# A change to a kernel

A Trainium2 kernel in raw Bass. Each change is traced through the code before it is run; then its result is given, and at the end why.

## The inputs

From the reference program:

~~~python
D_MODEL = 1024
BATCH = 1
SEQ = 128
DEPTH = 2
DEC_BATCH = 1
DEC_SEQ = 256
PAST_LEN = 128
F32 = jnp.float32
GRID_W = 64
N_HEADS = 8
N_KV_HEADS = 2
GQA_GROUP = N_HEADS // N_KV_HEADS
HEAD_DIM = 128
ATTN_W = N_HEADS * HEAD_DIM
KV_W = N_KV_HEADS * HEAD_DIM
WINDOW = 128
Q_BLOCK = 128
BAND = Q_BLOCK + 2 * WINDOW
ROPE_BASE = 10000.0
ROPE_PAIRS_PER_AXIS = HEAD_DIM // 4
D_RNN = 1024
LRU_BLOCKS = 16
LRU_BW = D_RNN // LRU_BLOCKS
LRU_C = 8.0
CONV_W = 4
CONV_LEFT = 2
N_EXPERTS = 16
N_GROUPS = 4
EXPERTS_PER_GROUP = N_EXPERTS // N_GROUPS
TOP_K = 2
D_EXPERT = 512
N_ADA = 6
EPS = 1e-6
IN_SPLITS = [ATTN_W, ATTN_W + KV_W, ATTN_W + 2 * KV_W, ATTN_W + 2 * KV_W + D_RNN,
             ATTN_W + 2 * KV_W + 2 * D_RNN, ATTN_W + 2 * KV_W + 2 * D_RNN + D_MODEL]
IN_COLS = ATTN_W + 2 * KV_W + 2 * D_RNN + 2 * D_MODEL
kernel_name = "hybrid_dit_prefix_swa_rglru_moe_step"
~~~

The reference program's inputs, by name, type and shape:

~~~text
x_prompt: float32 [1, 128, 1024]
x_sample: float32 [1, 256, 1024]
cache_k: float32 [1, 2, 128, 2, 128]
cache_v: float32 [1, 2, 128, 2, 128]
state_h: float32 [1, 2, 2, 1024]
c: float32 [1, 1024]
c_ctx: float32 [1024]
norm1_g: float32 [2, 1024]
norm2_g: float32 [2, 1024]
w_ada: float32 [2, 1024, 6144]
b_ada: float32 [2, 6144]
w_in: float32 [2, 1024, 5632]
conv_w: float32 [2, 4, 1024]
conv_b: float32 [2, 1024]
lru_wa: float32 [2, 2, 16, 64, 64]
lru_ba: float32 [2, 2, 1024]
lru_wx: float32 [2, 2, 16, 64, 64]
lru_bx: float32 [2, 2, 1024]
lru_lambda: float32 [2, 2, 1024]
attn_sink: float32 [2, 8]
w_attn_proj: float32 [2, 1024, 1024]
w_rnn_proj: float32 [2, 1024, 1024]
w_out: float32 [2, 1024, 1024]
router_w: float32 [1024, 16]
router_b: float32 [16]
w_gate_up: float32 [2, 16, 1024, 1024]
w_down: float32 [2, 16, 512, 1024]
final_norm_g: float32 [1024]
~~~

## The kernel

This version passes the check below. Parts that the changes do not touch are left out, as marked.

~~~python
import math
from contextlib import ExitStack
import numpy as np
import concourse.bass as bass
from concourse import mybir
F32 = mybir.dt.float32
F32R = mybir.dt.float32r
BF16 = mybir.dt.bfloat16
U32 = mybir.dt.uint32
I32 = mybir.dt.int32
ALU = mybir.AluOpType
ACT = mybir.ActivationFunctionType
AX = mybir.AxisListType
P = 128
D = 1024
KT = D // P
DEPTH = 2
CTX, LAT = 128, 256
T = CTX + LAT
TT = T // P
HEADS, KVH, HD = 8, 2, 128
GRP = HEADS // KVH
SCALE = HD ** -0.5
LATK = LAT + P
NADA = 6
NE, NG, EG = 16, 4, 4
DE = 512
EPS = 1e-6
# ... lines 29 to 34 stand in the diff
MORE = (2 * T - 1) // CAP
BLOCKS = NE + MORE
EVEN = BLOCKS + BLOCKS % 2
SEG = 3
CW = CTX + SEG + LAT
# ... lines 40 to 45 left out
ADA_FIRST = range(4)
# ... lines 47 to 63 left out
SPOTS = 8
# ... lines 65 to 68 left out
def chunk_slots():
    last, slot_uses, spot_uses, out = [-1] * SPOTS, [0] * SLOTS, [0] * SPOTS, []
# ... lines 71 to 83 left out
SPLIT = [(kind, n) for kind in ("q", "xr", "gr", "ap", "rp", "wo") for n in range(KT)]
SPLIT_AT = {t: n for n, t in enumerate(SPLIT)}
# ... lines 86 to 89 left out
UNITS = [(h, b) for h in range(HEADS) for b in range(3)]
# ... lines 91 to 93 left out
def gemm_order():
    o = [(0, "ada", c) for c in ADA_START]
    for l in range(DEPTH):
# ... lines 97 to 112 left out
                o += [(l, "gate_a", i - KT), (l, "gate_x", i - KT)]
        for kind in ("ap", "rp", "wo"):
            for n in range(KT):
# ... lines 116 to 124 stand in the diff
    o += [(l, "kc", 0) for l in range(DEPTH)]
    for l in range(DEPTH):
        o += [(l, "mod", c) for c in range(4, 8)]
        for i in range(len(UNITS)):
            o.append((l, "pt", i))
            if i in (3, 7):
# ... lines 131 to 140 stand in the diff
def build(nc, x_prompt, x_sample, cache_k, cache_v, state_h, c, c_ctx, norm1_g, norm2_g, w_ada, b_ada,
          w_in, conv_w, conv_b, lru_wa, lru_ba, lru_wx, lru_bx, lru_lambda, attn_sink, w_attn_proj,
          w_rnn_proj, w_out, router_w, router_b, w_gate_up, w_down, final_norm_g,
          consts, y_prompt, y_sample, new_k, new_v, new_h):
    ctx = ExitStack()
    with ctx:
        sb_at = {}
        def sb(name, shape, dt=F32):
            sb_at[name] = nc.sbuf_base, shape
            return ctx.enter_context(nc.sbuf_tensor(name, shape, dt))
        def sb_r(name):
            base, shape = sb_at[name]
            return nc.alloc_sbuf_tensor_at(name + "_r", shape, F32R, offset=-(-base // 32) * 32)
        sems = {}
        def S(name):
            if name not in sems:
                sems[name] = ctx.enter_context(nc.semaphore(name))
            return sems[name]
        ring = sb("ring", [P, SLOTS, KT * CHUNK])
        xT = sb("xT", [P, KT, T])
        hT = sb("hT", [P, KT, T])
# ... lines 162 to 169 left out
        xc = sb("xc", [P, KT, CW])
# ... lines 171 to 175 left out
        ident, rotm, cosT, sinT = con[:, 0:128], con[:, 128:256], con[:, 256:512], con[:, 512:768]
        mask = [con[:, 768:896], con[:, 896:1024]]
        before = con[:, 1024:1152]
# ... lines 179 to 185 left out
        sel_e = con[:, 1193 + BLOCKS + CAP:1193 + BLOCKS + CAP + NE]
        ones = sb("ones", [P, P])
# ... lines 188 to 191 left out
        modT = sb("modT", [P, 48, 2])
        modA = sb("modA", [P, 4, KT, 2])
# ... lines 194 to 199 left out
        rs = hyb[:, 0:T]
        pr = sb("pr", [P, 2, LATK])
        pt = sb("pt", [P, 2, LATK])
        smx = sb("smx", [P, 2, 8])
        tmp = sb("tmp", [P, 7, CW])
# ... lines 205 to 210 left out
        rw = sb("rw", [P, KT, 32])
        rt = pt[:, :, :].rearrange("p i n -> p (i n)")[:, 0:14 * TT * NE].rearrange("p (i t e) -> p i t e", i=14, t=TT)
        rt4 = sb("rt4", [P, 10, TT * NG])
        rt1 = sb("rt1", [P, 4, TT])
# ... lines 215 to 220 stand in the diff
        gates = sb("gates", [P, 2, TT])
        posu = sb("posu", [P, 2, TT], U32)
        nrt = sb("nrt", [P, 4])
        nri = sb("nri", [1, 1 + MORE], I32)
        ids = sb("ids", [P, BLOCKS], U32)
# ... lines 226 to 228 left out
        grf = gr[:, :, :].rearrange("p k t -> p (k t)")
        gaf = ga[:, :, :].rearrange("p k t -> p (k t)")
        gbf = gb[:, :, :].rearrange("p k t -> p (k t)")
# ... lines 232 to 248 left out
        def place(name, after, past=0, dt=F32):
            base = -(-sb_at[after][0] // 32) * 32 + past
# ... lines 251 to 268 left out
        y_rows = gbf
        gain_row = nc.alloc_sbuf_tensor_at("gain_row", [P, D], F32, offset=-(-sb_at["kT"][0] // 32) * 32)
        row_sums = [rt4[:, i, 0:TT] for i in range(5)]
        vrow = gaf[:, 0:DEPTH * 2 * P].rearrange("p (l i n) -> p l i n", l=DEPTH, i=2)
# ... lines 273 to 281 stand in the diff
        G, TB, SB, OB = banks[0:3], banks[3:5], banks[5:7], banks[7]
# ... lines 283 to 288 stand in the diff
            return G[G_AT[g] % 3]
        def g_free(g):
            return S(f"gbank_read{G_AT[g] % 3}")
        def g_read(eng, g):
            eng.wait_ge(g_free(g), G_AT[g] // 3 + 1)
        def t_ready(eng, g):
            eng.wait_ge(S("tran_done"), T_AT[g] + 1)
            return TB[T_AT[g] % 2]
        def t_free(g):
            return S(f"tbank_read{T_AT[g] % 2}")
        def t_read(eng, g):
            eng.wait_ge(t_free(g), T_AT[g] // 2 + 1)
        def split_no(l, kind, n):
            return l * len(SPLIT) + SPLIT_AT[kind, n]
        def w_high_part(kind, n):
            at = SPLIT_AT[kind, n]
            return w_parts[at % PAIRS_OF_PARTS][0] if at < EARLY else late_high[at % LATE_HIGHS]
        def w_low_part(l, kind, n):
            at = SPLIT_AT[kind, n]
# ... lines 308 to 351 left out
        STREAM = [slice(0, CTX), slice(CTX, T)]
# ... lines 353 to 406 left out
        def _(pe):
            def g_take(g):
                n = G_AT[g]
                if n >= 3:
                    pe.wait_ge(S(f"gbank_read{n % 3}"), n // 3)
                return G[n % 3]
# ... lines 413 to 417 left out
            def run_on(bank, times, width=512):
                for _ in range(times):
                    pe.matmul(bank[:, 0:width], ident, con[:, 256:256 + width], start=True, stop=True)
# ... lines 421 to 442 left out
            def modulation(l, cc):
                s = weights(l, f"ada{cc}")
                bank = g_take((l, "ada", cc))
                for k in range(KT):
                    g = 32 * (k % 4)
                    mm = pe.matmul(bank[g:g + 32, :], cpad[:, k, :], slot_kn(s)[:, k, :],
                                   start=(k < 4), stop=(k >= 4), tile_position=(0, g))
                mm.then_inc(S("gemm_done"), 1)
            def mod_sum(l, cc):
                g_read(pe, (l, "ada", cc))
                bank = t_take((l, "mod", cc))
                for j in range(4):
                    mm = pe.matmul(bank[:, 2 * j:2 * j + 2], adap[:, cc % 2, j * P:(j + 1) * P], sumsel,
                                   start=(j == 0), stop=(j == 3), skip_group_check=True)
                mm.then_inc(S("tran_done"), 1)
# ... lines 458 to 486 left out
            def vectors_turned(l):
# ... lines 488 to 490 left out
                pe.transpose(bank[:, 128:192], vrow[0:64, l, 1, :], ident[0:64, 0:64]).then_inc(S("tran_done"), 1)
# ... lines 492 to 499 left out
            for l in range(DEPTH):
                bank = t_take((l, "kc", 0))
                for g in range(KVH):
                    mm = pe.transpose(bank[:, g * P:(g + 1) * P], kcache[:, l, g * P:(g + 1) * P], ident)
                mm.then_inc(S("tran_done"), 1)
            for l in range(DEPTH):
                sq_base = TT + l * 2 * KT
# ... lines 507 to 514 stand in the diff
                    pe.wait_ge(S("scaled_a"), l * KT)
                    for g in range(KVH):
                        product((l, "k", g), s, g, lambda k: xc[:, k, 0:T + 2], width=T + 2)
# ... lines 518 to 525 left out
                mm.then_inc(S("gemm_done"), 1)
# ... lines 527 to 591 left out
                for i in range(3 * KT):
# ... lines 593 to 605 left out
                    if i >= KT:
# ... lines 607 to 610 left out
                        for which, name in ((0, "gate_a"), (1, "gate_x")):
                            bank = g_take((l, name, n))
                            pe.matmul(bank[:, 0:CW], gatew[:, which, n % 2, :], xc[:, j, :],
                                      start=True, stop=True).then_inc(S("gemm_done"), 1)
# ... lines 615 to 620 stand in the diff
                    for n in range(KT):
                        if n == 0 and name == "rp":
                            pe.wait_ge(S("rnn_ready"), (l + 1) * KT)
                        if n == 0 and name == "wo":
                            pe.wait_ge(S("merged_ready"), (l + 1) * KT)
# ... lines 626 to 667 stand in the diff
                    for i in range(min(t + 1, TT)):
                        lhs = before_b if i == t else ones_b
# ... lines 670 to 676 stand in the diff
                    mm = pe.matmul(bank[0:CAP, 0:EVEN], hot_c[:, i, :], hot_b[:, i, :], start=(i == 0), stop=(i == 5))
                mm.then_inc(S("tran_done"), 1)
# ... lines 679 to 719 left out
                def xturn(e):
                    n = l * NE + e
                    pe.wait_ge(S(f"row_gathered{e % 2}"), 16 * (l * NE // 2 + e // 2 + 1))
                    if e == 0:
                        for b in range(2):
                            pe.wait_ge(S(f"tbank_read{b}"), len(range(b, T_AT[(l, "ids", 0)] + 1, 2)))
                    else:
                        pe.wait_ge(S("xgT_low"), n)
                    turn_rows(e, xg[e % 2], S("x_turned"), TB)
                def gu(e):
                    n = l * NE + e
                    pe.wait_ge(S("xgT_high"), n + 1)
                    if e == 0:
                        done = G_AT[(l, "logits", 0)]
                        for b in range(2):
                            pe.wait_ge(S(f"gbank_read{b}"), len(range(b, done + 1, 3)))
                    for q in range(4):
                        split_piece(f"gu{e}", G, by_k(xgT_high, KT), by_k(xgT_low, KT), q, 4,
                                    (S("xgT_low"), n + 1))
                def dn(e):
# ... lines 740 to 746 left out
                def aturn(e):
                    n = l * NE + e
                    pe.wait_ge(S("act_ready"), n + 1)
# ... lines 750 to 756 stand in the diff
                    gu(e)
                    if e + 1 < NE:
# ... lines 759 to 840 left out
        def _(ac):
            chain = [0]
            def link(ins):
                chain[0] += 1
                ins.then_inc(S("act_chain"), 1)
                ac.wait_ge(S("act_chain"), chain[0])
# ... lines 847 to 870 left out
            def ada_copy(l, cc):
                bank = g_ready(ac, (l, "ada", cc))
                n = l * 12 + cc
                if n >= 2:
                    m = n - 2
                    ac.wait_ge(S("tran_done"), T_AT[(m // 12, "mod", m % 12)] + 1)
                ac.activation(adap[:, cc % 2, :], bank[:, :], ACT.Copy).then_inc(g_free((l, "ada", cc)), 1)
# ... lines 878 to 885 left out
            ac.activation(sp[:, 1, :, :], sp[:, 0, :, :], ACT.Exp, scale=-1.0).then_inc(S("lam_exp"), 1)
            for l in range(DEPTH):
                def high_part(at):
# ... lines 889 to 891 left out
                    if at >= EARLY + LATE_HIGHS:
                        ac.wait_ge(S("gemm_done"), G_AT[(l, *SPLIT[at - LATE_HIGHS])] + 1)
                    elif at > EARLY:
                        ac.wait_ge(S("gemm_done"), G_AT[(l, "gb", KT - 1)] + 1)
                    elif PAIRS_OF_PARTS <= at < EARLY:
                        ac.wait_ge(S("gemm_done"), G_AT[(l, *SPLIT[at - PAIRS_OF_PARTS])] + 1)
                    elif l == 0:
# ... lines 899 to 916 stand in the diff
                    bank = g_ready(ac, g)
                    ac.activation(dst, bank[:, 0:width], ACT.Copy).then_inc(g_free(g), 1)
# ... lines 919 to 947 left out
                def exps(u):
# ... lines 949 to 955 left out
                    ac.activation(pr[:, u % 2, 0:w], SB[u % 2][:, 0:w], ACT.Exp, bias=smx[:, u % 2, 1:2],
                                  scale=SCALE, accum_out=smx[:, u % 2, 2:3])
# ... lines 958 to 1001 left out
                for i in range(3 * KT):
# ... lines 1003 to 1021 left out
                    else:
# ... lines 1023 to 1025 left out
                        ac.activation(dst[:, j, :], bank[:, 0:T], ACT.Tanh, scale=0.5).then_inc(g_free(g), 1)
# ... lines 1027 to 1031 left out
                    if i >= 1:
                        att_copy(i - 1)
                att_copy(23)
# ... lines 1035 to 1066 stand in the diff
                bank = t_ready(ac, (l, "state", 0))
                if l:
                    ac.wait_ge(S("state_stored"), 16 * l)
                ac.activation(hrow[:, :], bank[0:16, 0:P], ACT.Copy).then_inc(t_free((l, "state", 0)), 1)
                t_read(ac, (l, "state", 0))
                ac.dma_start(new_h[0, l].rearrange("d (k p) -> (d k) p", p=P), hrow[:, :]).then_inc(S("state_stored"), 16)
                def piece_high(name, q):
                    p = PIECE_AT[(l, f"{name}.{q}")]
                    u, use, _ = CHUNK_SLOT[CHUNK_AT[(l, f"{name}.{q}")]]
                    ac.wait_ge(S(f"piece_loaded{u}"), 16 * (use + 1))
                    if p >= HIGHS:
                        ac.wait_ge(S("piece_used"), p - HIGHS + 1)
                    ac.activation(highs[p % HIGHS], spots[u], ACT.Copy).then_inc(S("piece_high"), 1)
# ... lines 1080 to 1093 left out
                def copy_y(e):
                    n = l * NE + e
                    ac.wait_ge(S("piece_used"), PIECE_AT[(l, f"dn{e}.1")] + 1)
                    if n >= 2:
                        ac.wait_ge(S(f"y_stored{e % 2}"), 16 * (l * SENT // 2 + e // 2))
                    ac.activation(yo[e % 2].rearrange("p (i n) -> p i n", i=2), SB_pair, ACT.Copy).then_inc(S("y_copied"), 1)
                def store_y(e):
                    n = l * NE + e
                    ac.wait_ge(S("y_copied"), n + 1)
                    ac.dma_start(yd[e * CAP:(e + 1) * CAP, :], yo[e % 2][0:CAP, :]).then_inc(S(f"y_stored{e % 2}"), 16)
                def hold_y(i):
                    e = SENT + i
                    ac.wait_ge(S("piece_used"), PIECE_AT[(l, f"dn{e}.1")] + 1)
                    ac.wait_ge(S(f"y_stored{e % 2}"), 16 * (l + 1) * SENT // 2)
                    ac.activation(held_high[i].rearrange("p (i n) -> p i n", i=2), (SB_pair, G_pair)[i], ACT.Copy,
                                  scale=slot_gate[:, e:e + 1]).then_inc(S("y_copied"), 1)
# ... lines 1110 to 1117 stand in the diff
                        copy_act(e - 1)
                    if e < NE - 1:
                        piece_high(f"gu{e}", 3)
# ... lines 1121 to 1147 left out
                def one_more(b):
                    with ac.If(more > b):
                        ac.wait_ge(S(f"x_pe{l}"), b * 5 + 1)
                        for i in range(2):
                            ins = ac.activation(xgT[:, i * 4:(i + 1) * 4, 0:CAP],
# ... lines 1153 to 1199 left out
        def _(ve):
            chain = [0]
            def link(ins):
                chain[0] += 1
                ins.then_inc(S("dve_chain"), 1)
                ve.wait_ge(S("dve_chain"), chain[0])
                return ins
# ... lines 1207 to 1262 left out
            def mod_add(l, cc):
                bank = t_ready(ve, (l, "mod", cc))
                b = v_ada(l, cc * 4, cc * 4 + 4)
                pair = bank[:, 0:8].rearrange("p (j s) -> p j s", s=2)
                ve.tensor_tensor(modT[:, cc * 4:cc * 4 + 4, 0], pair[:, :, 0], b, ALU.add)
                ve.tensor_tensor(modT[:, cc * 4:cc * 4 + 4, 1], pair[:, :, 1], b, ALU.add)\
                    .then_inc(t_free((l, "mod", cc)), 1)
                kk = 4 * (cc % 2)
                m = modT[:, cc * 4:cc * 4 + 4, :]
                if cc // 2 in (1, 4):
                    t_read(ve, (l, "mod", cc))
                    g0 = 88 if cc // 2 == 1 else 96
                    g = vec[:, l, 0, g0 + kk:g0 + kk + 4]
                    for st in range(2):
                        link(ve.scalar_tensor_tensor(modA[:, cc // 8, kk:kk + 4, st], m[:, :, st], 1.0, g, ALU.add, ALU.mult))
                elif cc // 2 == 2:
                    t_read(ve, (l, "mod", cc))
                    link(ve.tensor_scalar(modA[:, 2, kk:kk + 4, :], m, 0.5, None, ALU.mult))
# ... lines 1281 to 1300 stand in the diff
                    mod_add(0, 1)
                    mod_add(0, 3)
                    ve.nop().then_inc(S("first_mods"), 1)
# ... lines 1304 to 1318 left out
                def key_out(g):
# ... lines 1320 to 1322 left out
                    for st in range(2):
                        ins = ve.tensor_scalar(kT[:, g, STREAM[st]], kT[:, g, STREAM[st]], shift_k[:, g, st:st + 1], None, ALU.add)
                        if st == 0:
                            link(ins)
                    ins.then_inc(g_free((l, "k", g)), 1)
# ... lines 1328 to 1335 stand in the diff
                    low_part(at)
                def rope(kind, i):
                    bank = g_ready(ve, (l, kind, i))
                    x = (kT if kind == "krot" else qT)[:, i, CTX:T]
                    turned = tmp[:, 6, 0:LAT]
                    ve.tensor_tensor(turned, bank[:, 0:LAT], sinT, ALU.mult).then_inc(g_free((l, kind, i)), 1)
# ... lines 1342 to 1344 left out
                    ve.nop().then_inc(S("rope_done"), 1)
                def conv(j):
# ... lines 1347 to 1349 left out
                    for i in range(1, 4):
                        ins = ve.scalar_tensor_tensor(xc[:, j, :], x[:, i:i + CW], v_conv(l, i, j), xc[:, j, :], ALU.mult, ALU.add)
# ... lines 1352 to 1461 left out
                for n in range(KT):
# ... lines 1463 to 1465 left out
                    ve.scalar_tensor_tensor(ga[:, n, :], ga[:, n, :], 1.0, bank[:, 0:T], ALU.add, ALU.mult)\
                        .then_inc(g_free((l, "ap", n)), 1)
                for n in range(KT):
# ... lines 1469 to 1471 left out
                    ve.scalar_tensor_tensor(gb[:, n, :], gb[:, n, :], 1.0, bank[:, 0:T], ALU.add, ALU.mult)\
                        .then_inc(g_free((l, "rp", n)), 1)
                    g_read(ve, (l, "rp", n))
                    link(ve.tensor_tensor(ga[:, n, :], ga[:, n, :], gb[:, n, :], ALU.add))
# ... lines 1476 to 1481 stand in the diff
                    bank = g_ready(ve, (l, "wo", n))
                    for st in range(2):
                        ins = ve.scalar_tensor_tensor(xT[:, n, STREAM[st]], bank[:, STREAM[st]], modA[:, 2, n, st:st + 1],
                                                      xT[:, n, STREAM[st]], ALU.mult, ALU.add)
                    ins.then_inc(g_free((l, "wo", n)), 1)
                    g_read(ve, (l, "wo", n))
# ... lines 1488 to 1498 stand in the diff
                link(ve.tensor_scalar(R(0), R(0), 1.0, None, ALU.add))
                link(ve.reciprocal(R(1), R(0)))
                link(ve.tensor_tensor(R(2), R(1), bc_e(rb[:, :]), ALU.add))
                quad = rt[:, 2, :, :].rearrange("p t (g i) -> p (t g) i", i=EG)
# ... lines 1503 to 1537 left out
                p2 = lambda i: rt2[:, i, :, :]
# ... lines 1539 to 1562 left out
                for k in range(2, T // CAP):
                    ins = ve.scalar_tensor_tensor(over, rank, float(CAP * k), over_, ALU.is_ge, ALU.add)
# ... lines 1565 to 1586 left out
                for pick in range(2):
                    ts = slice(pick * TT, (pick + 1) * TT)
                    ins = ve.tensor_tensor(hot_b[:, ts, :], same_b[:, ts, :], tok_of, ALU.mult)
                ins.then_inc(S("hot_ready"), 1)
# ... lines 1591 to 1600 stand in the diff
                        link(ve.tensor_scalar(e_tmp[0:1, :], e_upto[0:1, :], float(b), None, ALU.is_le))
                        link(ve.tensor_reduce(nrt[0:1, 0:1], e_tmp[0:1, :], AX.X, ALU.add))
                        link(ve.tensor_scalar(nri[0:1, 1 + b:2 + b], nrt[0:1, 0:1], float(NE - 1), None, ALU.min))
                    ve.nop().then_inc(S("blocks_known"), 1)
                def tokens_of(i, block):
                    for t in range(TT):
                        ins = ve.tensor_scalar(id_of[:, t, i:i + 1], ids_f[:, block:block + 1], float(-t * P), None, ALU.add)
                    return ins
                def choose(i, dst):
                    for t in range(TT):
# ... lines 1611 to 1621 stand in the diff
                        ins = choose(i, select[i])
                    ins.then_inc(S("selected"), 1)
                def piece_low(name, q):
                    p = PIECE_AT[(l, f"{name}.{q}")]
                    u = CHUNK_SLOT[CHUNK_AT[(l, f"{name}.{q}")]][0]
                    ve.wait_ge(S("piece_high"), p + 1)
# ... lines 1628 to 1688 left out
                def one_more(b):
                    with ve.If(more > b):
# ... lines 1691 to 1702 left out
                        for g in range(KT):
                            ins = add_group(g)
# ... lines 1705 to 1717 left out
                ve.tensor_scalar(row_sums[2], row_sums[0], 1.0 / D, EPS, ALU.mult, ALU.add).then_inc(S("first_half"), 1)
                ve.wait_ge(S("gain_loaded"), 16)
                for t in range(TT):
                    ve.wait_ge(S("final_rms"), t + 1)
                    link(ve.reciprocal(row_sums[4][:, t:t + 1], row_sums[3][:, t:t + 1]))
                    for half in range(2):
                        n = 2 * t + half
                        ve.scalar_tensor_tensor(y_rows[:, n * 512:(n + 1) * 512], row_banks[half][t][:, :],
                                                row_sums[4][:, t:t + 1], gain_row[:, half * 512:(half + 1) * 512],
                                                ALU.mult, ALU.mult).then_inc(S(("y_out_a", "y_out_b")[half]), 1)
        @block.gpsimd
        def _(po):
# ... lines 1730 to 1744 stand in the diff
                        q = m - 2
                        po.wait_ge(S("gemm_done"), G_AT[(q // 16, "gate_x", q % 16)] + 1)
                    for which, w in enumerate((lru_wa, lru_wx)):
# ... lines 1748 to 1759 stand in the diff
                        po.wait_ge(S("x_turned"), n - 1)
                    gather(xg[e % 2][0:CAP, :], ids[0:CAP, e:e + 1], S(f"row_gathered{e % 2}"))
                for b in range(2):
                    po.wait_ge(S(f"y_stored{b}"), 16 * (l + 1) * SENT // 2)
                po.wait_ge(S("places_known"), l + 1)
# ... lines 1765 to 1772 stand in the diff
                    with po.If(more > b):
                        if b == 0:
                            po.wait_ge(S("piece_used"), (l + 1) * len(PIECES) // DEPTH)
                        else:
                            po.wait_ge(S(f"x_added{l}"), b)
# ... lines 1778 to 1783 left out
                if l + 1 < DEPTH:
                    po.wait_ge(S("first_mods"), 2 * l + 4)
                    po.wait_ge(S("group_added"), l * KT + 1)
# ... lines 1787 to 1795 left out
def shape_constants():
    ident = np.eye(P, dtype=np.float32)
    rot = np.zeros((P, P), np.float32)
    half = HD // 2
# ... lines 1800 to 1807 left out
    m0 = np.where(j <= i, 0.0, -BIG)
    m1 = np.where(j >= i, 0.0, -BIG)
    before = (i < j).astype(np.float32)
# ... lines 1811 to 1819 stand in the diff
def kernel(**inputs):
    import concourse.bacc as _bacc
# ... lines 1822 to 1824 left out
    for name in _INS:
        a = np.ascontiguousarray(inputs[name])
        arrays[f"in_{name}"] = a
        args.append(nc.dram_tensor(f"in_{name}", a.shape, mybir.dt.from_np(a.dtype), kind="ExternalInput").ap())
    a = shape_constants()
    arrays["shape_constants"] = a
    args.append(nc.dram_tensor("shape_constants", a.shape, F32, kind="ExternalInput").ap())
    for i, shape in enumerate(_OUTS):
        args.append(nc.dram_tensor(f"out_{i}", shape, F32, kind="ExternalOutput").ap())
# ... lines 1834 to 1836 left out
~~~

## The check

Each version is built for the chip and then run in the instruction-level simulator with its race detector on. The run must end, and the outputs must be finite and agree with the reference within bounds. A version can fail by a data race, a semaphore race, a deadlock, NaN or inf, wrong values, a read of memory that it has not written, or a refusal by the build. The simulator fills memory that was never written with NaN and refuses most reads of bytes that still belong to an earlier tile.

## Change 1, to the kernel above

~~~diff
--- before.py
+++ after.py
@@ -29,6 +29,7 @@
 CHUNK = 512
 SLOTS = 3
 CAP = 128
+NOWHERE = 512
 HELD = 2
 LAG = 3
 SENT = NE - HELD
@@ -116,9 +117,9 @@
                 o.append((l, kind, n))
                 if (kind, n) in ADA_AFTER and ADA_AFTER[kind, n][0] + l < DEPTH:
                     o.append((l + ADA_AFTER[kind, n][0], "ada", ADA_AFTER[kind, n][1]))
+        o.append((l, "logits", 0))
         if l + 1 < DEPTH:
             o += [(l + 1, "ada", c) for c in (2, 3)]
-        o.append((l, "logits", 0))
     return o
 def tran_order():
     o = [(0, "vec", 0)] + [(0, "mod", c) for c in ADA_START] + [(l, "vec", 0) for l in range(1, DEPTH)]
@@ -131,10 +132,12 @@
                 o.append((l, "mod", 8 + i // 4))
         o += [(l, "mod", 10), (l, "mod", 11)]
         if l + 1 < DEPTH:
-            o += [(l + 1, "mod", c) for c in ADA_FIRST]
+            o += [(l + 1, "mod", c) for c in ADA_FIRST[0:2]]
         o += [(l, "h2", i) for i in range(2 * TT)]
         o += [(l, "state", 0), (l, "rank", 0)]
         o += [(l, "ids", 0)]
+        if l + 1 < DEPTH:
+            o += [(l + 1, "mod", c) for c in ADA_FIRST[2:4]]
     return o
 G_AT = {g: n for n, g in enumerate(gemm_order())}
 T_AT = {g: n for n, g in enumerate(tran_order())}
@@ -215,6 +218,7 @@
         rt2 = sb("rt2", [P, 9, 2, TT])
         ids_f = sb("ids_f", [P, BLOCKS])
         shift_k = sb("shift_k", [P, KVH, 2])
+        rstd_c = sb("rstd_c", [P, TT])
         slot_gate = sb("slot_gate", [P, EVEN])
         id_of = sb("id_of", [P, TT, HELD])
         lpart = tmp[:, 3, 0:T]
@@ -273,9 +277,12 @@
         kcache = gaf[:, 512:512 + DEPTH * 256].rearrange("p (l n) -> p l n", l=DEPTH)
         hot_c = gbf_r[:, 0:6 * CAP].rearrange("p (i c) -> p i c", i=6)
         hot_b = gbf_r[:, 768:768 + 6 * EVEN].rearrange("p (i b) -> p i b", i=6)
-        same_b = tmp[:, 0, 0:6 * EVEN].rearrange("p (i b) -> p i b", i=6)
+        same_b = tmp[:, 4, 0:6 * EVEN].rearrange("p (i b) -> p i b", i=6)
         hot_f = hot_c.bitcast(F32)
-        gate_b = tmp[:, 1, 0:6 * EVEN].rearrange("p (i b) -> p i b", i=6)
+        shift_row = gbf[0:1, 1024:3072].rearrange("a (s n) -> a s n", s=2)
+        bias_part, bias_row = pr[:, 1, 0:2], pr[0:1, 0, 0:2 * NE]
+        shift_turned = pr[0:KT, 0, P:3 * P].rearrange("k (s p) -> k s p", s=2)
+        gate_b = tmp[:, 5, 0:6 * EVEN].rearrange("p (i b) -> p i b", i=6)
         all_banks = ctx.enter_context(nc.psum_tensor("bank", [P, 8, 512], F32))
         banks = [all_banks[:, i, :] for i in range(8)]
         G_pair, TB_pair, SB_pair = all_banks[:, 0:2, :], all_banks[:, 3:5, :], all_banks[:, 5:7, :]
@@ -283,6 +290,7 @@
         sum_banks = [OB, TB[0], TB[1], G[2], SB[0], SB[1], G[0], G[1]]
         row_banks = [sum_banks[0:3], sum_banks[3:6]]
         h2d = nc.dram_tensor("h2_rows", (T, D), F32, kind="Internal").ap()
+        shift_d = nc.dram_tensor("shift_rows", (DEPTH, 2, D), F32, kind="Internal").ap()
         yd = nc.dram_tensor("expert_rows", (SENT * CAP, D), F32, kind="Internal").ap()
         def g_ready(eng, g):
             eng.wait_ge(S("gemm_done"), G_AT[g] + 1)
@@ -507,8 +515,8 @@
                 def h_all(k):
                     return hT[:, k, :]
                 def h_ready(k):
-                    pe.wait_ge(S("h_ready_p"), 2 * l * KT + k + 1)
-                    pe.wait_ge(S("h_ready_a"), 2 * l * KT + k + 1)
+                    pe.wait_ge(S("h_ready_p"), l * KT + k + 1)
+                    pe.wait_ge(S("h_ready_a"), l * KT + k + 1)
                 s = weights(l, "kv")
                 if l:
                     pe.wait_ge(S("scaled_p"), l * KT)
@@ -615,6 +623,22 @@
                     if i >= 1:
                         attend(i - 1)
                 attend(3 * KT - 1)
+                def shift_logits():
+                    pe.wait_ge(S("exp_done"), (l + 1) * len(UNITS))
+                    t_read(pe, (l, "mod", 7))
+                    for k in range(KT):
+                        g = 32 * (k % 4)
+                        mm = pe.matmul(SB[0][g:g + 32, 0:2], rw[:, k, :], modT[:, 24 + k, :],
+                                       start=(k < 4), stop=(k >= 4), tile_position=(0, g))
+                    for st in range(2):
+                        mm = pe.transpose(SB[0][0:KT, (st + 1) * P:(st + 2) * P], modT[:, 24:32, st], ident)
+                    mm.then_inc(S("shift_logits"), 1)
+                def bias_turned():
+                    pe.wait_ge(S("bias_part"), l + 1)
+                    for st in range(2):
+                        mm = pe.matmul(SB[0][0:1, 16 + st * NE:16 + (st + 1) * NE], bias_part[:, st:st + 1], sel_e,
+                                       start=True, stop=True, skip_group_check=True)
+                    mm.then_inc(S("bias_turned"), 1)
                 pe.wait_ge(S("att_split"), (l + 1) * HEADS)
                 for name, high, low in (("ap", parts_r[:, 0], parts_r[:, 1]), ("rp", qT_r, gr_r),
                                         ("wo", parts_r[:, 0], parts_r[:, 1])):
@@ -626,42 +650,50 @@
                         split_product(l, name, n, high, low)
                         if n and name == "wo":
                             square_sum(gr, n - 1, slice(0, T), sq_base + n)
+                        if (name, n) == ("rp", 0):
+                            shift_logits()
+                        if (name, n) == ("rp", 3):
+                            bias_turned()
                         for plan, do in ((ADA_SUM_AFTER, mod_sum), (ADA_AFTER, modulation)):
                             if (name, n) in plan and plan[name, n][0] + l < DEPTH:
                                 do(l + plan[name, n][0], plan[name, n][1])
+                logits = g_take((l, "logits", 0))
+                def raw_logits(k):
+                    pe.wait_ge(S("router_p"), l * KT + k + 1)
+                    pe.wait_ge(S("router_a"), l * KT + k + 1)
+                    g = 32 * (k % 4)
+                    return pe.matmul(logits[g:g + 32, 0:T], rw[:, k, :], xc[:, k, 0:T],
+                                     start=(k < 4), stop=(k >= 4), tile_position=(0, g))
+                for k in range(KT - 1):
+                    raw_logits(k)
                 square_sum(gr, KT - 1, slice(0, T), sq_base + KT).then_inc(S("ss_done"), 1)
-                if l + 1 < DEPTH:
-                    modulation(l + 1, 2)
-                    modulation(l + 1, 3)
-                    mod_sum(l + 1, 2)
-                    mod_sum(l + 1, 3)
-                else:
-                    run_on(SB[1], 5)
-                bank = g_take((l, "logits", 0))
-                for k in range(KT):
-                    pe.wait_ge(S("h_ready_p"), (2 * l + 1) * KT + k + 1)
-                    pe.wait_ge(S("h_ready_a"), (2 * l + 1) * KT + k + 1)
-                    g = 32 * (k % 4)
-                    mm = pe.matmul(bank[g:g + 32, 0:T], rw[:, k, :], hT[:, k, :],
-                                   start=(k < 4), stop=(k >= 4), tile_position=(0, g))
-                mm.then_inc(S("gemm_done"), 1)
-                def h2_rows(i):
+                raw_logits(KT - 1).then_inc(S("gemm_done"), 1)
+                pe.wait_ge(S("rms_ready"), 2 * l + 2)
+                for t in range(TT):
+                    mm = pe.matmul(SB[1][:, t:t + 1], rs[0:1, t * P:(t + 1) * P], ones[0:1, 0:1],
+                                   start=True, stop=True, skip_group_check=True)
+                mm.then_inc(S("rms_turned"), 1)
+                g_read(pe, (l, "logits", 0))
+                pe.wait_ge(S("bias_known"), l + 1)
+                for t in range(TT):
+                    st = 0 if t == 0 else 1
+                    out = SB[0][:, t * NE:(t + 1) * NE]
+                    pe.matmul(out, lpart[:, t * P:(t + 1) * P], sel_e, start=True, stop=False, skip_group_check=True)
+                    mm = pe.matmul(out, rs[0:1, t * P:(t + 1) * P], bias_row[:, st * NE:(st + 1) * NE],
+                                   start=False, stop=True, skip_group_check=True)
+                mm.then_inc(S("logits_turned"), 1)
+                pe.wait_ge(S("shift_back"), 16 * (l + 1))
+                for i in range(2 * TT):
+                    t, half = divmod(i, 2)
                     bank = t_take((l, "h2", i))
                     for k in range(4):
-                        mm = pe.transpose(bank[:, k * P:(k + 1) * P], hT[:, i % 2 * 4 + k, i // 2 * P:(i // 2 + 1) * P], ident)
-                    mm.then_inc(S("tran_done"), 1)
-                h2_rows(0)
-                pe.wait_ge(S("logits_copied"), l + 1)
-                for t in range(TT):
-                    mm = pe.matmul(OB[:, t * NE:(t + 1) * NE], lpart[:, t * P:(t + 1) * P], sel_e,
-                                   start=True, stop=True, skip_group_check=True)
-                mm.then_inc(S("logits_turned"), 1)
-                for i in range(1, 2 * TT):
-                    h2_rows(i)
+                        pe.matmul(bank[:, k * P:(k + 1) * P], xc[:, half * 4 + k, t * P:(t + 1) * P], ident,
+                                  is_transpose=True, start=(k == 0), stop=False, skip_group_check=True)
+                    pe.matmul(bank[:, :], rs[0:1, t * P:(t + 1) * P], shift_row[:, min(t, 1), half * 512:(half + 1) * 512],
+                              start=False, stop=True, skip_group_check=True).then_inc(S("tran_done"), 1)
                 bank = t_take((l, "state", 0))
                 pe.wait_ge(S("hlast_ready"), (l + 1) * 16)
                 pe.transpose(bank[0:16, 0:P], hlast[:, :], ident).then_inc(S("tran_done"), 1)
-                run_on(SB[1], 2, T)
                 bank = t_take((l, "rank", 0))
                 pe.wait_ge(S("picked"), l + 1)
                 for t in range(TT + 1):
@@ -670,7 +702,11 @@
                         mm = pe.matmul(bank[:, t * NE:(t + 1) * NE], lhs, picks_b[:, i, :],
                                        start=(i == 0), stop=(i == min(t, TT - 1)), skip_group_check=True)
                 mm.then_inc(S("tran_done"), 1)
-                run_on(SB[1], 4)
+                if l + 1 < DEPTH:
+                    modulation(l + 1, 2)
+                    modulation(l + 1, 3)
+                else:
+                    run_on(SB[1], 4)
                 bank = t_take((l, "ids", 0))
                 pe.wait_ge(S("hot_ready"), l + 1)
                 for i in range(6):
@@ -750,7 +786,10 @@
                     for k in range(4):
                         mm = pe.transpose(OB[:, k * CAP:(k + 1) * CAP], act[0:CAP, k * P:(k + 1) * P], ident[0:CAP, 0:CAP])
                     mm.then_inc(S("act_turned"), 1)
-                run_on(SB[1], 3)
+                if l + 1 < DEPTH:
+                    mod_sum(l + 1, 2)
+                    mod_sum(l + 1, 3)
+                run_on(SB[1], 2)
                 xturn(0)
                 run_on(SB[1], 1)
                 for e in range(NE):
@@ -899,18 +938,16 @@
                         ac.wait_ge(S("tran_done"), T_AT[(DEPTH - 1, "kc", 0)] + 1)
                     ac.activation(w_high_part(kind, n), slot_kn(s)[:, :, n % 4 * P:(n % 4 + 1) * P], ACT.Copy)\
                         .then_inc(S("w_high"), 1)
-                def modulated(which):
-                    base = (2 * l + which) * KT
+                def modulated():
                     for k in range(KT):
-                        if which == 0 and k % 4 == 0:
+                        if k % 4 == 0:
                             ac.wait_ge(S("first_mods"), 2 * l + k // 4 + 1)
-                        ac.wait_ge(S("xn_ready"), base + k + 1)
+                        ac.wait_ge(S("xn_ready"), l * KT + k + 1)
                         ac.activation(hT[:, k, CTX:T], hT[:, k, CTX:T], ACT.Identity,
-                                      bias=modT[:, which * 24 + k, 1:2], scale=modA[:, which, k, 1:2])\
-                            .then_inc(S("h_ready_a"), 1)
+                                      bias=modT[:, k, 1:2], scale=modA[:, 0, k, 1:2]).then_inc(S("h_ready_a"), 1)
                 if l:
                     rms(2 * l)
-                modulated(0)
+                modulated()
                 for at in range(AHEAD):
                     high_part(at)
                 def copy_out(g, dst, width):
@@ -1035,32 +1072,39 @@
                 high_part(EARLY + 1)
                 lru_tables(15)
                 lru_root(15)
+                def scaled(k):
+                    g_read(ac, (l, "wo", k))
+                    ac.activation(xc[:, k, CTX:T], xT[:, k, CTX:T], ACT.Copy, scale=modA[:, 1, k, 1:2])\
+                        .then_inc(S("router_a"), 1)
                 for at in range(EARLY, len(SPLIT)):
                     if at + AHEAD < len(SPLIT):
                         high_part(at + AHEAD)
+                    if SPLIT[at] == ("rp", 6):
+                        ac.wait_ge(S("shift_copied"), l + 1)
+                        ac.dma_start(shift_d[l].rearrange("s (k p) -> k s p", p=P), shift_turned).then_inc(S("shift_out"), 16)
+                    if SPLIT[at] == ("wo", 4):
+                        ac.wait_ge(S("merged_ready"), (l + 1) * KT)
+                        ac.wait_ge(S("shift_out"), 16 * (l + 1))
+                        ac.dma_start(shift_row, shift_d[l].rearrange("(a s) n -> a s n", a=1)).then_inc(S("shift_back"), 16)
+                    if SPLIT[at][0] == "wo" and SPLIT[at][1]:
+                        scaled(SPLIT[at][1] - 1)
                     ahead, cc = ADA_AFTER.get(SPLIT[at], (DEPTH, 0))
                     if l + ahead < DEPTH:
                         ada_copy(l + ahead, cc)
+                scaled(KT - 1)
                 rms(2 * l + 1)
                 ac.activation(smx[:, 0, 7:8], ones[:, 0:1], ACT.Exp)
-                if l + 1 < DEPTH:
-                    ada_copy(l + 1, 2)
-                    ada_copy(l + 1, 3)
-                modulated(1)
-                bank = g_ready(ac, (l, "logits", 0))
-                ac.activation(lpart, bank[:, 0:T], ACT.Copy).then_inc(g_free((l, "logits", 0)), 1)
-                g_read(ac, (l, "logits", 0))
-                ac.nop().then_inc(S("logits_copied"), 1)
+                ac.wait_ge(S("rstd_known"), l + 1)
+                ac.wait_ge(S("logits_turned"), l + 1)
+                for t in range(TT):
+                    ins = ac.activation(rt[:, 0, t, :], SB[0][:, t * NE:(t + 1) * NE], ACT.Exp, scale=rstd_c[:, t:t + 1])
+                ins.then_inc(S("logits_exp"), 1)
                 for t in range(TT):
                     for i in range(2):
                         g = (l, "h2", t * 2 + i)
                         bank = t_ready(ac, g)
-                        ac.activation(grf[:, t * 1024 + i * 512:t * 1024 + (i + 1) * 512], bank[:, :], ACT.Copy)\
-                            .then_inc(t_free(g), 1)
-                        if t == 0 and i == 0:
-                            ac.wait_ge(S("logits_turned"), l + 1)
-                            ac.activation(rt[:, 0, :, :].rearrange("p t e -> p (t e)"), OB[:, 0:TT * NE], ACT.Exp, scale=-1.0)\
-                                .then_inc(S("logits_exp"), 1)
+                        ac.activation(grf[:, t * 1024 + i * 512:t * 1024 + (i + 1) * 512], bank[:, :], ACT.Copy,
+                                      scale=rstd_c[:, t:t + 1]).then_inc(t_free(g), 1)
                     for i in range(2):
                         t_read(ac, (l, "h2", t * 2 + i))
                     ac.dma_start(h2d[t * P:(t + 1) * P, :], grf[:, t * 1024:(t + 1) * 1024]).then_inc(S("h2_stored"), 16)
@@ -1110,8 +1154,12 @@
                 def scale_rows(t):
                     ac.wait_ge(S(f"back{t}"), 32 * (l + 1))
                     ac.activation(yg[t][0], yg[t][0], ACT.Copy, scale=gates[:, 0, t:t + 1]).then_inc(S("rows_scaled"), 1)
-                for q in range(3):
-                    piece_high("gu0", q)
+                piece_high("gu0", 0)
+                if l + 1 < DEPTH:
+                    ada_copy(l + 1, 2)
+                    ada_copy(l + 1, 3)
+                piece_high("gu0", 1)
+                piece_high("gu0", 2)
                 copy_x(0)
                 for e in range(NE):
                     if e >= 1:
@@ -1281,20 +1329,14 @@
                 elif cc // 2 == 5:
                     t_read(ve, (l, "mod", cc))
                     link(ve.tensor_copy(modA[:, 3, kk:kk + 4, :], m))
-            norms = [0]
-            def rstd():
-                norms[0] += 1
-                ve.wait_ge(S("rms_ready"), norms[0])
-                link(ve.reciprocal(rs, rs))
             for l in range(DEPTH):
-                def normed():
-                    rstd()
-                    for k in range(KT):
-                        ve.tensor_tensor(hT[:, k, :], xT[:, k, :], rs, ALU.mult).then_inc(S("xn_ready"), 1)
                 if l == 0:
                     small_vectors(0)
                     mod_add(0, 0)
-                normed()
+                ve.wait_ge(S("rms_ready"), 2 * l + 1)
+                link(ve.reciprocal(rs, rs))
+                for k in range(KT):
+                    ve.tensor_tensor(hT[:, k, :], xT[:, k, :], rs, ALU.mult).then_inc(S("xn_ready"), 1)
                 if l == 0:
                     mod_add(0, 2)
                     ve.nop().then_inc(S("first_mods"), 1)
@@ -1328,8 +1370,8 @@
                 for i in range(2):
                     if l:
                         key_out(i)
-                    ve.wait_ge(S("h_ready_p"), 2 * l * KT + 4 * i + 4)
-                    ve.wait_ge(S("h_ready_a"), 2 * l * KT + 4 * i + 4)
+                    ve.wait_ge(S("h_ready_p"), l * KT + 4 * i + 4)
+                    ve.wait_ge(S("h_ready_a"), l * KT + 4 * i + 4)
                     ks = slice(4 * i, 4 * i + 4)
                     halves(parts_r[:, 0, ks, :], parts_r[:, 1, ks, :], hT[:, ks, :]).then_inc(S("h_split"), 1)
                 for at in range(AHEAD):
@@ -1476,6 +1518,14 @@
                     halves(parts_r[:, 0, n, :], parts_r[:, 1, n, :], ga[:, n, :]).then_inc(S("merged_ready"), 1)
                     if n in (1, 5):
                         mod_add(l, 10 + n // 4)
+                    if n == 2:
+                        ve.wait_ge(S("shift_logits"), l + 1)
+                        ve.tensor_copy(shift_turned, SB[0][0:KT, P:3 * P].rearrange("k (s p) -> k s p", s=2))\
+                            .then_inc(S("shift_copied"), 1)
+                        ve.tensor_copy(bias_part, SB[0][:, 0:2]).then_inc(S("bias_part"), 1)
+                    if n == 5:
+                        ve.wait_ge(S("bias_turned"), l + 1)
+                        ve.tensor_copy(bias_row, SB[0][0:1, 16:16 + 2 * NE]).then_inc(S("bias_known"), 1)
                 for n in range(KT):
                     if n + AHEAD < KT:
                         low_part(EARLY + 2 * KT + n + AHEAD)
@@ -1488,11 +1538,10 @@
                     ve.tensor_tensor(gr[:, n, :], xT[:, n, :], xT[:, n, :], ALU.mult).then_inc(S("sq_ready"), 1)
                     if n in (1, 5) and l + 1 < DEPTH:
                         mod_add(l + 1, n // 4)
-                normed()
-                if l + 1 < DEPTH:
-                    mod_add(l + 1, 2)
-                    mod_add(l + 1, 3)
-                    ve.nop().then_inc(S("first_mods"), 2)
+                bank = g_ready(ve, (l, "logits", 0))
+                ve.tensor_copy(lpart, bank[:, 0:T]).then_inc(g_free((l, "logits", 0)), 1)
+                ve.wait_ge(S("rms_turned"), l + 1)
+                ve.reciprocal(rstd_c[:, :], SB[1][:, 0:TT]).then_inc(S("rstd_known"), 1)
                 ve.wait_ge(S("logits_exp"), l + 1)
                 R = lambda i: rt[:, i, :, :]
                 bc_e = lambda v: v.rearrange("p (a e) -> p a e", a=1).broadcast_to([P, TT, NE])
@@ -1591,10 +1640,15 @@
                 gate_of = gates[:, :, :].rearrange("p a (t c) -> p (a t) c", c=1).broadcast_to([P, 2 * TT, EVEN])
                 ve.tensor_tensor(gate_b, same_b, gate_of, ALU.mult).then_inc(S("gates_placed"), 1)
                 bank = t_ready(ve, (l, "ids", 0))
-                ve.tensor_copy(ids[0:CAP, :], bank[0:CAP, 0:BLOCKS]).then_inc(S("ids_known"), 1)
-                ve.tensor_copy(ids_f[0:CAP, :], bank[0:CAP, 0:BLOCKS]).then_inc(t_free((l, "ids", 0)), 1)
+                ve.tensor_scalar(ids[0:CAP, :], bank[0:CAP, 0:BLOCKS], float(NOWHERE), None, ALU.add).then_inc(S("ids_known"), 1)
+                ve.tensor_scalar(ids_f[0:CAP, :], bank[0:CAP, 0:BLOCKS], float(NOWHERE), None, ALU.add)\
+                    .then_inc(t_free((l, "ids", 0)), 1)
                 ve.wait_ge(S("gates_turned"), l + 1)
                 ve.tensor_copy(slot_gate[:, :], OB[:, 0:EVEN]).then_inc(S("slot_gates"), 1)
+                if l + 1 < DEPTH:
+                    mod_add(l + 1, 2)
+                    mod_add(l + 1, 3)
+                    ve.nop().then_inc(S("first_mods"), 2)
                 def count_more():
                     link(ve.tensor_copy(nri[0:1, 0:1], e_upto[0:1, NE - 1:NE]))
                     for b in range(MORE):
@@ -1611,11 +1665,10 @@
                         ins = ve.tensor_scalar(dst[:, t * P:(t + 1) * P], num_c, id_of[:, t, i:i + 1], None, ALU.is_equal)
                     return ins
                 def places_of_rows():
-                    keep, place_f = p2(2), p2(3)
+                    keep = p2(2)
                     link(ve.tensor_scalar(keep, blk, float(SENT), None, ALU.is_lt))
                     ve.tensor_tensor(gates[:, :, :], gates[:, :, :], keep, ALU.mult)
-                    link(ve.scalar_tensor_tensor(place_f, blk, float(CAP), row, ALU.mult, ALU.add))
-                    link(ve.scalar_tensor_tensor(posu[:, :, :], place_f, 1.0, keep, ALU.mult, ALU.mult))
+                    link(ve.scalar_tensor_tensor(posu[:, :, :], blk, float(CAP), row, ALU.mult, ALU.add))
                     ve.nop().then_inc(S("places_known"), 1)
                     for i in range(HELD):
                         link(tokens_of(i, SENT + i))
@@ -1730,15 +1783,12 @@
             po.memset(gatew[:, :, :, :], 0.0).then_inc(S("gatew_zero"), 1)
             po.wait_ge(S("gatew_zero"), 1)
             for l in range(DEPTH):
-                def modulated(which):
-                    base = (2 * l + which) * KT
-                    for k in range(KT):
-                        if which == 0 and k % 4 == 0:
-                            po.wait_ge(S("first_mods"), 2 * l + k // 4 + 1)
-                        po.wait_ge(S("xn_ready"), base + k + 1)
-                        po.tensor_scalar(hT[:, k, 0:CTX], hT[:, k, 0:CTX], modA[:, which, k, 0:1],
-                                         modT[:, which * 24 + k, 0:1], ALU.mult, ALU.add).then_inc(S("h_ready_p"), 1)
-                modulated(0)
+                for k in range(KT):
+                    if k % 4 == 0:
+                        po.wait_ge(S("first_mods"), 2 * l + k // 4 + 1)
+                    po.wait_ge(S("xn_ready"), l * KT + k + 1)
+                    po.tensor_scalar(hT[:, k, 0:CTX], hT[:, k, 0:CTX], modA[:, 0, k, 0:1],
+                                     modT[:, k, 0:1], ALU.mult, ALU.add).then_inc(S("h_ready_p"), 1)
                 for n, (d, j) in enumerate(PAIRS):
                     m = l * 16 + n
                     if m >= 2:
@@ -1748,12 +1798,16 @@
                         for half in range(2):
                             po.dma_start(gatew[half * 64:half * 64 + 64, which, n % 2, half * 64:half * 64 + 64],
                                          w[l, d, 2 * j + half]).then_inc(S(f"gatew_loaded{n % 2}"), 16)
-                modulated(1)
+                for k in range(KT):
+                    g_read(po, (l, "wo", k))
+                    po.tensor_scalar(xc[:, k, 0:CTX], xT[:, k, 0:CTX], modA[:, 1, k, 0:1], None, ALU.mult)\
+                        .then_inc(S("router_p"), 1)
                 po.wait_ge(S("ids_known"), l + 1)
                 po.wait_ge(S("h2_stored"), (l + 1) * TT * 16)
                 def gather(dst, idx, sem):
                     po.indirect_dma_start(out=dst, out_offset=None, in_=h2d[:, :],
-                                          in_offset=bass.IndirectOffsetOnAxis(ap=idx, axis=0)).then_inc(sem, 16)
+                                          in_offset=bass.IndirectOffsetOnAxis(ap=idx, axis=0),
+                                          bounds_check=T - 1, oob_is_err=False).then_inc(sem, 16)
                 for e in range(NE):
                     n = l * NE + e
                     if e >= 2:
@@ -1765,8 +1819,8 @@
                 for t in range(TT):
                     for pick in range(2):
                         po.indirect_dma_start(out=yg[t][pick], out_offset=None, in_=yd[:, :],
-                                              in_offset=bass.IndirectOffsetOnAxis(ap=posu[:, pick, t:t + 1], axis=0))\
-                            .then_inc(S(f"back{t}"), 16)
+                                              in_offset=bass.IndirectOffsetOnAxis(ap=posu[:, pick, t:t + 1], axis=0),
+                                              bounds_check=SENT * CAP - 1, oob_is_err=False).then_inc(S(f"back{t}"), 16)
                 po.wait_ge(S("blocks_known"), l + 1)
                 more = po.value_load(nri[0:1, 0:1], min_val=0, max_val=MORE)
                 def one_more(b):
@@ -1811,9 +1865,9 @@
     sumsel = np.zeros((P, 2))
     sumsel[0::32, 0] = 1
     sumsel[1::32, 1] = 1
-    sel_e = np.concatenate([np.eye(32, NE)] * 4, 0)
+    sel_e = -np.concatenate([np.eye(32, NE)] * 4, 0)
     row = lambda v: np.tile(np.asarray(v, np.float32)[None, :], (P, 1))
-    tok = np.arange(T).reshape(TT, P).T
+    tok = np.arange(T).reshape(TT, P).T - NOWHERE
     parts = [ident, rot, np.cos(ang), np.sin(ang), m0, m1, before, sumsel, row(NE - np.arange(NE)),
              row(NG - np.arange(NG)), tok, row(np.arange(NE)), row(np.arange(BLOCKS)), row(np.arange(CAP)), sel_e]
     return np.concatenate([np.asarray(p, np.float32) for p in parts], 1)
~~~

### Trace

1. The hunks in order.
 - `NOWHERE = 512` is new.
 - `gemm_order` puts "logits" before the next layer's ada 2 and 3. `tran_order` moves mod 2 and 3 of layer 1 behind "ids".
 - `rstd_c` is new. `same_b` and `gate_b` move to `tmp` rows 4 and 5. `shift_row` (gbf), `bias_part`, `bias_row`, `shift_turned` (pr) and `shift_d` (DRAM) are new.
 - PE: h_ready counts are halved. `shift_logits`, `bias_turned`, `raw_logits`, the rms turn, the logits turn and h2 with a rank-1 shift are new. Ada 2, 3 and mod 2, 3 move.
 - ACT: `scaled`, two shift DMAs and the Exp from SB[0] are new; the h2 copy is scaled by `rstd_c`.
 - DVE: the second norm goes, and bias and shift copies, lpart, `rstd_c` and the ids offset come in.
 - Pool: xc scaling and bounds on the gathers. Constants: `sel_e` negated, `tok` minus 512.

2. PE and order tables. Issue order after "wo" is logits, then rank, then modulation 2 and 3, then ids. In gemm order logits precedes ada 2 and 3: agreed. In tran order h2, state, rank, ids, mod 2, mod 3 match PE: `mod_sum(l + 1, 2)` follows ids. Removed `mod_sum` stood before h2, in the old order. DVE reads ids and then `mod_add(l + 1, 2)`: agreed. ACT's `ada_copy(l+1, 2)` waits for tran_done of m = 12: (1,"mod",0), from the wo phase, already done.

3. Do ada 2 and 3 disturb G counts? `gu(0)` waits on gbank 0 and gbank 1 for `len(range(b, done + 1, 3))` with done = G_AT[logits]. For l = 0 the uses after logits are ada 2 and ada 3. They occupy banks (done+1)%3 and (done+2)%3, both read by `ada_copy`. `gu(0)` no longer waits for those reads through that line. PE however runs `mod_sum(l + 1, 2)` and `mod_sum(l + 1, 3)` first, and each does `g_read(pe, (l, "ada", cc))`, waiting for the ACT read. So G is free before `gu(0)`. Closed.

4. TB: `xturn(0)` waits on tbank_read for uses up to T_AT ids. Mod 2 and mod 3 come after ids, one per bank, and are read by DVE's `mod_add`. `t_take` of each waits for the earlier uses only. Then `turn_rows(0, xg[0], x_turned, TB)` writes TB. What orders it after `mod_add(l + 1, 2)` and `mod_add(l + 1, 3)`?
 - `xturn(0)` waits row_gathered0 ≥ 16. The gather needs `ids_known`, incremented by DVE's first ids op, which precedes the mod_adds on DVE.
 - It waits tbank_read up to ids: for mod 2's and mod 3's banks that is the use before them. So mod_add's reads are outside these counts.
 - DVE between ids_known and mod_add: ids_f, a wait on `gates_turned` (PE side, unseen), slot_gate copy, then mod_add(2), mod_add(3).
 - The `run_on(SB[1], 1)` and `run_on(SB[1], 2)` write only SB[1].
 Does anything else make PE wait for mod_add? `mod_sum(3)` takes the bank after mod 2's; they alternate, so its t_take waits for ids or rank, not mod 2.

5. Does the gather indirectly order it? Gather for e = 0 waits `ids_known`, `h2_stored`; Pool waits on neither mod_add nor first_mods there. `turn_rows` is in lines left out; whether it waits on something like `xgT_high` is not visible. For e = 0 the explicit tbank wait in `xturn` exists precisely since turn_rows would not cover it. A possible cover is an unseen wait in lines 679 to 719. On the printed lines, PE may write TB[1] while DVE reads mod 2's 8 columns.

6. Which wait does `tbank_read` give exactly? `len(range(b, T_AT + 1, 2))` counts uses with number ≤ ids. If mod 2 is use N+1 and mod 3 is N+2, then one bank requires only use N−1 and the other use N. Mod reads increment to one more each; ≥ passes earlier. The next layer's takes count through T_AT, so nothing deadlocks. The missing wait is real in layer 0 only. Timing of the indirect gather is long against DVE's few ops, but a detector judges order, not time.

7. Rows: `shift_row` [1,1024:3072] in gbf. gb is written by the rp phase until `merged_ready`; the ACT DMA waits for `merged_ready` (l+1)*KT. Are the hi/lo parts of wo in gb? They are `parts_r`. `hot_c` uses gbf 0:768 and `hot_b` up to 768+6*EVEN. With MORE = 767//128 = 5, BLOCKS 21, EVEN 22, it ends at 900, below 1024. Closed. Reads of shift_row by h2 wait for `shift_back`.

8. `pr` reuse: `pr[:, u % 2]` is written by exps and read by the pt transposes; `shift_logits` waits `exp_done` for all units and DVE writes pr after that. Transposes of pr on PE precede `shift_logits` in PE order, and its increment follows them. Closed. SB[0] likewise: exp read it, per `exp_done`. Next-layer exps rewrite pr after the bias matmuls, ahead of them on PE and ordered through many waits. `bias_turned` reads `bias_part`, DVE-signalled.

9. SB[0] logits turn: writes columns 0:48 after `bias_known`, after DVE read columns 16:48. The shift copy of 128:384 precedes on DVE. Start clears bits on bank quadrants, harmless to data. Each out group is start then accumulate before the next group, so sums hold. SB[1] columns 0:3 are read by DVE's reciprocal; PE later `run_on(SB[1], 4)` comes after `picked`, which follows on DVE. In layer 0 that run_on is dropped. Closed.

10. Values. RMS r = sqrt value; logits raw = W·(x·A); turned = −(raw + r·bias); Exp with scale 1/r gives exp(−(raw/r + bias)): right. H2 rows: the transpose starts the bank with one `first_mm`, later ones overwrite where the bits are clear. The skill's PSUM page excepts 1- and 2-byte transposes only, and an fp32 transpose sets bits. The rank-1 adds r·shift, and scaling by 1/r is right. For the shift matmul, partition 0 rows: legal.

11. Ids: sum of hot·(tok−512)+512: empty slots get 512 > 383, skipped by the bound; stale xg rows carry earlier data, or NaN if xg was never written. Which tile xg aliases is in omitted lines. A skipped row with NaN would pass the transposes, yet there is NaN only if the memory is virgin. `hold_y` then scales by a zero gate. The printed lines do not show a memset of xg, and no new memset is in the diff.

12. Likewise yg: dropped picks have posu = blk*128+row unmasked, beyond 1791 when blk ≥ 14, skipped; `scale_rows` multiplies stale yg by zero gates. yg's location and prior contents are left out. If it aliases written float data such as ga or qT, it is finite.

13. Weighing: step 4's unordered TB reuse follows from printed lines in layer 0 on every schedule, unless turn_rows closes it unseen. Steps 11 and 12 rest on unseen buffers. The forecast is a race between PE's `turn_rows` and DVE's `mod_add(1, 2)` or `mod_add(1, 3)`, with unwritten rows of `xg` as the next candidate.

Verdict before the run: it fails with a data race (chance of passing: 36 in 100).

### Result

The version failed with a data race.

~~~text
PsumBankConflict: PSUM bank conflict (core 0): PE WRITE(bank) and the earlier DVE READ(bank) both use PSUM bank 3, partitions 0-31, and nothing orders them: the earlier instruction is DVE instruction #670 and engine PE is only synchronized with DVE instructions through #663.
Prior Instruction I-13603 : DVE TensorTensor out=[dt.float32@modT_set+25:[[96, 128], [2, 4]]] in=[dt.float32@bank_set+1537:[[4096, 128], [2, 4]], dt.float32@vec_set+268:[[512, 128], [1, 4]]] op=AluOpType.add  update:S[tbank_read0]++1
Current Instruction I-3293 :  PE Matmult wait:S[tbank_read1]>=25 out=[dt.float32@bank_set+1536:[[4096, 128], [1, 128]]] in=[dt.float32@con_set:[[1358, 128], [1, 128]], dt.float32@gr_set:[[3072, 128], [1, 128]]] start_tensor_calc=True stop_tensor_calc=True is_transpose=True tile_size=(128, 128) tile_position=(0, 0) 
~~~

## Trying a fix

Step 4 found it: `modT_set+25` is `modT[:, 12, 1]`, so DVE #670 is `mod_add(1, 3)` reading bank 3, `TB[0]`, while `xturn(0)` covers uses through "ids" and PE knows DVE only through #663. Its `tbank_read` counts must run to `(l + 1, "mod", 3)`, which also covers mod 2 in `TB[1]`.

~~~diff
--- before.py
+++ after.py
@@ -758,6 +758,7 @@
                     pe.wait_ge(S(f"row_gathered{e % 2}"), 16 * (l * NE // 2 + e // 2 + 1))
                     if e == 0:
+                        turned = T_AT[(l + 1, "mod", 3) if l + 1 < DEPTH else (l, "ids", 0)]
                         for b in range(2):
-                            pe.wait_ge(S(f"tbank_read{b}"), len(range(b, T_AT[(l, "ids", 0)] + 1, 2)))
+                            pe.wait_ge(S(f"tbank_read{b}"), len(range(b, turned + 1, 2)))
                     else:
                         pe.wait_ge(S("xgT_low"), n)
~~~

In layer 0 both counts rise by one and PE waits for the DVE reads of mod 2 and mod 3; in layer 1 they stay at ids. Both `mod_sum` calls precede `xturn(0)` on PE, so no deadlock should follow, provided the left-out `gates_turned` increment also precedes it. The G banks are covered by `g_read` in `mod_sum`. Rows skipped by the bounded gathers remain the chief risk: `gr` was filled with h2 rows, but the place of `yg` is not printed. Chance of passing: 72 in 100.

The patched version passed the check.

The run confirms the cause and the counting; the patched version was not run on a chip. The patch cures the fault: PE orders its write after the DVE reads of mod 2 and mod 3, and no longer overlaps `turn_rows` of `xturn(0)` with those reads. The forecast guessed at the left-out lines of `gates_turned` and `yg`; the pass shows no deadlock and no unwritten read there. The wait on mod 2's bank was not tested alone.

## Why change 1 failed

Rule: a TensorE write and a VectorE read on one PSUM bank and quadrant must be ordered; the Trainium skill's PSUM page says that the two collide. Before the change, mod 2 and mod 3 of the next layer stood ahead of "h2" in `tran_order`, so counting releases to "ids" covered their reads. On a chip the harm comes whenever the two accesses overlap; how often was not run.

The trace in hindsight. Step 4 decided it, by asking what orders `turn_rows` after the two `mod_add` calls; steps 5 and 6 added that neither the gather nor the `tbank_read` counts do. The result settles the cover that steps 4 and 5 left open: nothing in the left-out lines orders the pair. Step 11's doubt narrows too: the transpose reads `gr_set`, which DVE had filled with squares and ACT with h2 rows, so `xg[0]` is not virgin. The patched version keeps the gathers of steps 11 and 12 as they were, and passed. Steps 8, 11 and 12 rested partly on left-out lines.

To carry over. When a use of a rotating PSUM bank is moved later in the issue order, recheck every wait that counts releases up to a named last use before the bank is written outside the rotation.
